# A change to a kernel

A Trainium2 kernel in Tile. Each change is traced through the code before it is run; then its result is given, and at the end why.

## The inputs

From the reference program:

~~~python
D_MODEL = 1024
BATCH = 1
SEQ = 512
DEPTH = 1
HEAD_DIM = 64
SWA_HEADS = 8
SWA_KV_HEADS = 2
SWA_WINDOW = 128
SB_HEADS = 8
BLOCK = 128
SWA_Q = SWA_HEADS * HEAD_DIM
SWA_KV = SWA_KV_HEADS * HEAD_DIM
SB_W = SB_HEADS * HEAD_DIM
MIX_WIDTH = SWA_Q + SB_W
IN_COLS = SWA_Q + 2 * SWA_KV + 3 * SB_W
PEER_HEADS = 8
PEER_KEY_DIM = 256
PEER_N_KEYS = 128
PEER_N_EXPERTS = PEER_N_KEYS * PEER_N_KEYS
PEER_TOPK = 16
PEER_BLOCK = 128
DEEPNORM_ALPHA = (2.0 * DEPTH) ** 0.25
DEEPNORM_BETA = (8.0 * DEPTH) ** -0.25
LN_EPS = 1e-5
kernel_name = "hybrid_swa_stickbreak_peer_deepnorm_adaln"
_first_inputs = setup_inputs
_narrow_inputs = setup_inputs
~~~

The reference program's inputs, by name, type and shape:

~~~text
x: float32 [1, 512, 1024]
c: float32 [1, 1024]
w_ada: float32 [1, 1024, 6144]
b_ada: float32 [1, 6144]
w_in: float32 [1, 1024, 2304]
swa_sinks: float32 [1, 8]
group_norm_a: float32 [1, 512]
group_norm_b: float32 [1, 512]
w_out: float32 [1, 1024, 1024]
ln1_g: float32 [1, 1024]
ln1_b: float32 [1, 1024]
peer_w_q: float32 [1, 1024, 2048]
peer_sub_keys: float32 [1, 8, 2, 128, 128]
peer_u: float32 [1, 16384, 1024]
peer_v: float32 [1, 16384, 1024]
ln2_g: float32 [1, 1024]
ln2_b: float32 [1, 1024]
~~~

## The kernel

This version passes the check below.

~~~python
import math
from contextlib import ExitStack
import concourse.bass as bass
import concourse.tile as tile
from concourse import mybir
from concourse._compat import with_exitstack
F32 = mybir.dt.float32
F32R = mybir.dt.float32r
BF16 = mybir.dt.bfloat16
I32 = mybir.dt.int32
U32 = mybir.dt.uint32
AF = mybir.ActivationFunctionType
OP = mybir.AluOpType
AX = mybir.AxisListType
PSUM = bass.MemoryType.PSUM
DRAM = bass.MemoryType.DRAM
P = 128
D = 1024
DC = 8
S = 512
TB = 4
HD = 64
NH = 8
NK = 128
TOPK = 16
NHP = 16
EPS = 1e-5
ALPHA = 2.0 ** 0.25
NEG = -1e30
LOWEST = -3.0e38
ND = 384
TG = 32
NTG = ND // TG
LOOK = 32
WR = 4
RING = 4
UNITS_A = 236
EARLY = 2
LATE = 5
LAST = 120
CW = 80
STAIR = [(0, 1, 16, 0), (1, 1, 8, 16), (2, 1, 5, 24), (3, 1, 4, 32),
         (4, 1, 3, 40), (5, 3, 2, 48), (8, 8, 1, 72)]
def _d(nc, name, ap, eng=None):
    pass
@with_exitstack
def tile_block(ctx, tc, xr, xT, ccol, wada, bcol, brow, wqk, wv, sinks, gncol, wout,
               ln1c, ln1r, wq, keys, u_rows, uT, v_rows, ln2r, out):
    nc = tc.nc
    V, A, G, T = nc.vector, nc.scalar, nc.gpsimd, nc.tensor
    const = ctx.enter_context(tc.tile_pool(name="const", bufs=1))
    keep = ctx.enter_context(tc.tile_pool(name="keep", bufs=1))
    dram = ctx.enter_context(tc.tile_pool(name="dram", bufs=1, space=DRAM))
    wsp = ctx.enter_context(tc.tile_pool(name="wsp", bufs=2))
    small = ctx.enter_context(tc.tile_pool(name="small", bufs=2))
    A.preload_act_table_set("natural_log_exp_and_others")
    x1_d = dram.tile([S, D], F32, name="x1_d")
    w_d = dram.tile([NTG, P, NK * TG], F32, name="w_d")
    ones = const.tile([P, P], F32, name="ones")
    V.memset(ones, 1.0)
    ident = const.tile([P, P], F32, name="ident")
    G.affine_select(out=ident, in_=ones, pattern=[[1, P]], compare_op=OP.is_equal, fill=0.0,
                    base=0, channel_multiplier=-1)
    iota = const.tile([P, NK], F32, name="iota")
    G.iota(iota, pattern=[[1, NK]], base=0, channel_multiplier=0, allow_small_or_imprecise_dtypes=True)
    iota16 = const.tile([P, P, TOPK], BF16, name="iota16")
    G.iota(iota16, pattern=[[0, P], [1, TOPK]], base=0, channel_multiplier=0, allow_small_or_imprecise_dtypes=True)
    gate2 = keep.tile([P, D], F32, name="gate2")
    def split(src, hi, lo, eng=None):
        A.activation(hi, src, AF.Copy)
        (eng or V).tensor_tensor(lo, src, hi.bitcast(F32), op=OP.subtract)
    def load_split(src, shape, tag, pool, eng=None, rawtag=None, rawbufs=None):
        raw = pool.tile(shape, F32, name=f"{tag}raw", tag=rawtag or f"{tag}raw", bufs=rawbufs)
        nc.sync.dma_start(raw, src)
        hi = pool.tile(shape, F32R, name=f"{tag}hi", tag=f"{tag}hi")
        lo = pool.tile(shape, F32R, name=f"{tag}lo", tag=f"{tag}lo")
        split(raw, hi, lo, eng)
        return hi, lo
    def rsqrt(y, var, tmp):
        v, t = tmp
        V.tensor_scalar(v, var, EPS, None, op0=OP.add)
        A.activation(y, v, AF.Ln)
        A.activation(y, y, AF.Exp, scale=-0.5)
        V.tensor_tensor(t, y, y, op=OP.mult)
        V.tensor_tensor(t, t, v, op=OP.mult)
        V.tensor_scalar(t, t, -0.5, 1.5, op0=OP.mult, op1=OP.add)
        V.tensor_tensor(y, y, t, op=OP.mult)
    def layer_norm_core(r, xn, pool, nm, eng=None):
        st = pool.tile([P, 2, 6], F32, name=f"{nm}st")
        for i in range(2):
            V.bn_stats(out=st[:, i, :], in_=r[:, i * 512:(i + 1) * 512])
        mv = pool.tile([P, 2], F32, name=f"{nm}mv")
        V.bn_aggr(out=mv, in_=st)
        rs = pool.tile([P, 1], F32, name=f"{nm}rs")
        tm = pool.tile([P, 2], F32, name=f"{nm}tm")
        rsqrt(rs, mv[:, 1:2], [tm[:, 0:1], tm[:, 1:2]])
        if eng is None:
            V.tensor_scalar(xn, r, mv[:, 0:1], rs, op0=OP.subtract, op1=OP.mult)
        else:
            nb = pool.tile([P, 1], F32, name=f"{nm}nb")
            V.scalar_tensor_tensor(nb, mv[:, 0:1], -1.0, rs, op0=OP.mult, op1=OP.mult)
            A.activation(xn, r, AF.Identity, scale=rs, bias=nb)
    with ExitStack() as front:
        fc = front.enter_context(tc.tile_pool(name="fc", bufs=1, side="right", reuse_waits="tile"))
        fa_cm = tc.tile_pool(name="fa", bufs=2, side="right")
        fa = fa_cm.__enter__()
        fw_cm = tc.tile_pool(name="fw", bufs=2)
        fw = fw_cm.__enter__()
        ps_cm = tc.tile_pool(name="psf", bufs=2, space=PSUM)
        ps = ps_cm.__enter__()
        cc = fc.tile([P, DC], F32, name="cc")
        nc.sync.dma_start(cc, ccol)
        bc = fc.tile([P, 48], F32, name="bc")
        nc.sync.dma_start(bc, bcol)
        silu = fc.tile([P, DC], F32, name="silu")
        A.activation(silu, cc, AF.Exp, scale=-1.0)
        V.tensor_scalar(silu, silu, 1.0, None, op0=OP.add)
        V.reciprocal(silu, silu)
        V.tensor_tensor(silu, silu, cc, op=OP.mult)
        adac = fc.tile([P, 48], F32, name="adac")
        def ada_acc(g):
            acc = fa.tile([P, D], F32, name="acc")
            for q in range(4):
                w = fa.tile([P, 2, D], F32, name="wa", tag="big", bufs=4)
                nc.sync.dma_start(w, wada[g, :, q * 2 * D:(q + 1) * 2 * D].rearrange("p (c n) -> p c n", c=2))
                for i in range(2):
                    dc = q * 2 + i
                    if dc == 0:
                        V.tensor_scalar(acc, w[:, i], silu[:, 0:1], None, op0=OP.mult)
                    else:
                        V.scalar_tensor_tensor(acc, w[:, i], silu[:, dc:dc + 1], acc, op0=OP.mult, op1=OP.add)
            return acc
        def ada_cols(g):
            acc = ada_acc(g)
            p = ps.tile([P, 512], F32, name="adap", tag="m", bufs=1)
            for dc in range(DC):
                T.matmul(p[:, dc:dc + 1], acc[:, dc * P:(dc + 1) * P], ones[:, 0:1], start=True, stop=True,
                         skip_group_check=True)
            V.tensor_tensor(adac[:, g * 8:g * 8 + 8], p[:, :DC], bc[:, g * 8:g * 8 + 8], op=OP.add)
        def ada_rows(g, dst, i):
            acc = ada_acc(g)
            bb = fa.tile([P, D], F32, name="bb", bufs=1)
            nc.sync.dma_start(bb, brow[i:i + 1, :].to_broadcast([P, D]))
            for h in range(2):
                p = ps.tile([P, 512], F32, name="adap", tag="m", bufs=1)
                T.matmul(p, ones, acc[:, h * 512:(h + 1) * 512], start=True, stop=True)
                V.tensor_tensor(dst[:, h * 512:(h + 1) * 512], p, bb[:, h * 512:(h + 1) * 512], op=OP.add)
        def load_w_in(i):
            return load_split(wqk[i].rearrange("p (c n) -> p c n", c=DC), [P, DC, P], "u", wsp)
        hhi = fc.tile([P, DC, S], F32R, name="hhi")
        hlo = fc.tile([P, DC, S], F32R, name="hlo")
        ada_cols(0)
        ada_cols(1)
        oT = fw.tile([P, DC, S], F32, name="oT", bufs=1)
        xts = []
        for dc in range(DC):
            xt = oT[:, dc]
            nc.sync.dma_start(xt, xT[:, dc * S:(dc + 1) * S])
            xts.append(xt)
        w0, w1 = load_w_in(0), load_w_in(1)
        sc1 = fc.tile([P, DC], F32, name="sc1")
        V.tensor_scalar(sc1, adac[:, 8:16], 1.0, None, op0=OP.add)
        for dc in range(DC):
            xt = xts[dc]
            if dc % 2:
                A.activation(xt, xt, AF.Identity, scale=sc1[:, dc:dc + 1], bias=adac[:, dc:dc + 1])
            else:
                V.tensor_scalar(xt, xt, sc1[:, dc:dc + 1], adac[:, dc:dc + 1], op0=OP.mult, op1=OP.add)
            split(xt, hhi[:, dc], hlo[:, dc])
        def proj_chunk(i, nm, w=None):
            hi, lo = w or load_w_in(i)
            p = ps.tile([P, S], F32, name="pj", tag="m", bufs=1)
            for dc in range(DC):
                for n, (a, b) in enumerate(((hi, hhi), (hi, hlo), (lo, hhi))):
                    T.matmul(p, a[:, dc], b[:, dc], start=(dc == 0 and n == 0), stop=(dc == DC - 1 and n == 2))
            o = fw.tile([P, S], F32, name=nm, tag=nm)
            A.activation(o, p, AF.Copy, scale=0.125 if nm[0] == "q" else 1.0)
            return o
        vr = fw.tile([P, TB, 640], F32, name="vr", bufs=1)
        def proj_v():
            for half in range(2):
                raw = fa.tile([P, DC, 320], F32, name="vwraw", tag="big", bufs=4)
                nc.sync.dma_start(raw, wv[:, half].rearrange("p (c n) -> p c n", c=DC))
                hi = fa.tile([P, DC, 320], F32R, name="vwhi", tag="big", bufs=4)
                lo = fa.tile([P, DC, 320], F32R, name="vwlo", tag="big", bufs=4)
                split(raw, hi, lo)
                for tb in range(TB):
                    p = ps.tile([P, S], F32, name="pj", tag="m", bufs=1)
                    t = slice(tb * P, (tb + 1) * P)
                    for dc in range(DC):
                        for n, (a, b) in enumerate(((hhi, hi), (hhi, lo), (hlo, hi))):
                            T.matmul(p[:, :320], a[:, dc, t], b[:, dc], start=(dc == 0 and n == 0),
                                     stop=(dc == DC - 1 and n == 2))
                    A.activation(vr[:, tb, half * 320:(half + 1) * 320], p[:, :320], AF.Copy)
        negtri = fw.tile([P, P], F32, name="negtri", bufs=1)
        negone = fw.tile([P, P], F32, name="negone", bufs=1)
        V.memset(negone, -1.0)
        G.affine_select(out=negtri, in_=negone, pattern=[[-1, P]], compare_op=OP.is_ge, fill=0.0,
                        base=0, channel_multiplier=1)
        ZO = {0: 0, 1: 512, 3: 896, 2: 1024}
        ZW = 1280
        def causal(t):
            v3 = t.rearrange("p (a b) -> p a b", b=512)[:, :, :P] if t.shape[1] % 512 == 0 else None
            assert v3 is not None
            G.affine_select(out=v3, in_=v3, pattern=[[0, 3], [1, P]], compare_op=OP.is_gt, fill=0.0,
                            base=0, channel_multiplier=-1)
            G.affine_select(out=t[:, 896:1024], in_=t[:, 896:1024], pattern=[[1, P]], compare_op=OP.is_gt, fill=0.0,
                            base=0, channel_multiplier=-1)
        gn = fc.tile([P, DC], F32, name="gn")
        nc.sync.dma_start(gn, gncol)
        def finish_o(o, c):
            A.activation(oT[:, c], o, AF.Copy, scale=gn[:, c:c + 1])
            g = c // 4
            if c % 4 == 0:
                A.activation(sqa[:, g], o, AF.Square)
                return
            sq = fw.tile([P, S], F32, name="sq", bufs=1)
            A.activation(sq, o, AF.Square)
            G.tensor_tensor(sqa[:, g], sqa[:, g], sq, op=OP.add)
        sqa = fw.tile([P, 2, S], F32, name="sqa", bufs=1)
        def sb_pair(j, qt, kt):
            o = ps.tile([P, S], F32, name="oacc", tag="o")
            for r in range(2):
                rs = slice(r * HD, (r + 1) * HD)
                z = ps.tile([P, 1536], F32, name="z", tag="z", bufs=1)
                for kb in range(TB):
                    n = S - kb * P
                    T.matmul(z[:, ZO[kb]:ZO[kb] + n], kt[rs, kb * P:(kb + 1) * P], qt[rs, kb * P:],
                             start=(kb != 3), stop=False, skip_group_check=True)
                e = fw.tile([P, 1536], F32, name="e", bufs=3)
                A.activation(e[:, :ZW], z[:, :ZW], AF.Abs)
                A.activation(e[:, :ZW], e[:, :ZW], AF.Exp, scale=-1.0)
                A.activation(e[:, :ZW], e[:, :ZW], AF.Ln, bias=1.0)
                sp = e
                V.scalar_tensor_tensor(sp[:, :ZW], z[:, :ZW], 0.0, e[:, :ZW], op0=OP.max, op1=OP.add)
                causal(sp)
                su = fw.tile([P, 256], F32, name="su", bufs=1)
                V.tensor_tensor(su, sp[:, 640:896], sp[:, 1024:1280], op=OP.add)
                V.tensor_tensor(su[:, P:], su[:, P:], sp[:, 896:1024], op=OP.add)
                for kb in range(TB):
                    n = S - kb * P
                    T.matmul(z[:, ZO[kb]:ZO[kb] + n], negtri, sp[:, ZO[kb]:ZO[kb] + n], start=False,
                             stop=(kb == 3), skip_group_check=True)
                    if kb == 0:
                        T.matmul(z[:, 128:256], negone, sp[:, 512:640], start=False, stop=False, skip_group_check=True)
                        T.matmul(z[:, 256:512], negone, su, start=False, stop=False, skip_group_check=True)
                        continue
                    for k2 in range(kb + 1, TB):
                        n2 = S - k2 * P
                        T.matmul(z[:, ZO[kb] + n - n2:ZO[kb] + n], negone, sp[:, ZO[k2]:ZO[k2] + n2],
                                 start=False, stop=(k2 == 3), skip_group_check=True)
                a = e
                A.activation(a[:, :ZW], z[:, :ZW], AF.Exp)
                causal(a)
                h = 2 * j + r
                for kb in range(TB):
                    n = S - kb * P
                    T.matmul(o[rs, kb * P:], vr[:, kb, 128 + h * HD:128 + (h + 1) * HD], a[:, ZO[kb]:ZO[kb] + n],
                             start=(kb == 0), stop=(kb == 3), skip_group_check=True)
            finish_o(o, 4 + j)
        sink = fw.tile([P, NH], F32, name="sink", bufs=1)
        nc.sync.dma_start(sink, sinks.to_broadcast([P, NH]))
        dist = fw.tile([P, 2 * P], F32, name="dist", bufs=1)
        G.iota(dist, pattern=[[-1, 2 * P]], base=P, channel_multiplier=1, allow_small_or_imprecise_dtypes=True)
        def swa_pair(j, qt, kt):
            prs = fw.tile([P, TB, 2, 2 * P], F32, name="prs", bufs=1)
            nm = small.tile([P, TB, 2], F32, name="nm")
            den = small.tile([P, TB, 2], F32, name="den")
            bias = fw.tile([P, 2, 2 * P], F32, name="bias", bufs=1)
            for r in range(2):
                h = j + 4 * r
                V.tensor_scalar(bias[:, r], dist, -(2.0 ** (-(h + 1.0))), None, op0=OP.mult)
            for keep_op, base, cm, st in ((OP.is_ge, P, 1, -1), (OP.is_gt, 0, -1, 1)):
                G.affine_select(out=bias, in_=bias, pattern=[[0, 2], [st, 2 * P]], compare_op=keep_op, fill=NEG,
                                base=base, channel_multiplier=cm)
            for qh in range(2):
                for r in range(2):
                    h = j + 4 * r
                    rs = slice(r * HD, (r + 1) * HD)
                    z = ps.tile([P, 2, 2 * P], F32, name="zs", tag="s")
                    for q2 in range(2):
                        qb = 2 * qh + q2
                        k0 = P if qb == 0 else 0
                        T.matmul(z[:, q2, k0:], qt[rs, qb * P:(qb + 1) * P],
                                 kt[rs, (qb - 1) * P + k0:(qb + 1) * P], start=True, stop=True, skip_group_check=True)
                    for q2 in range(2):
                        qb = 2 * qh + q2
                        k0 = P if qb == 0 else 0
                        V.tensor_tensor_reduce(out=prs[:, qb, r, k0:], in0=z[:, q2, k0:], in1=bias[:, r, k0:],
                                               scale=1.0, scalar=sink[:, h:h + 1], op0=OP.add, op1=OP.max,
                                               accum_out=nm[:, qb, r:r + 1])
            V.tensor_scalar(nm, nm, -1.0, None, op0=OP.mult)
            es = small.tile([P, TB, 2], F32, name="es")
            for r in range(2):
                h = j + 4 * r
                V.tensor_scalar(es[:, :, r], nm[:, :, r], sink[:, h:h + 1], None, op0=OP.add)
            A.activation(es, es, AF.Exp)
            for qb in range(TB):
                k0 = P if qb == 0 else 0
                for r in range(2):
                    A.activation(prs[:, qb, r, k0:], prs[:, qb, r, k0:], AF.Exp, bias=nm[:, qb, r:r + 1],
                                 accum_out=den[:, qb, r:r + 1])
            V.tensor_tensor(den, den, es, op=OP.add)
            V.reciprocal(den, den)
            for qb in range(TB):
                k0 = P if qb == 0 else 0
                for r in range(2):
                    V.tensor_scalar(prs[:, qb, r, k0:], prs[:, qb, r, k0:], den[:, qb, r:r + 1], None, op0=OP.mult)
            o = ps.tile([P, S], F32, name="oacc", tag="o")
            for r in range(2):
                blocks = [(qb, kb) for qb in range(TB) for kb in ((qb - 1, qb) if qb else (qb,))]
                for n0 in (0, 4):
                    part = blocks[n0:n0 + 4]
                    w = len(part) * P
                    pt = ps.tile([P, 512], F32, name="pt", tag="s")
                    for n, (qb, kb) in enumerate(part):
                        c0 = P if kb == qb else 0
                        T.transpose(pt[:, n * P:(n + 1) * P], prs[:, qb, r, c0:c0 + P], ident)
                    pts = fw.tile([P, 512], F32, name="pts")
                    A.activation(pts[:, :w], pt[:, :w], AF.Copy)
                    for n, (qb, kb) in enumerate(part):
                        T.matmul(o[r * HD:(r + 1) * HD, qb * P:(qb + 1) * P], vr[:, kb, r * HD:(r + 1) * HD],
                                 pts[:, n * P:(n + 1) * P], start=(n == 0 and n0 == 0), stop=(n0 == 4 and n == 2),
                                 skip_group_check=True)
            finish_o(o, j)
        gate1 = fc.tile([P, D], F32, name="gate1")
        q0, k0 = proj_chunk(0, "q", w0), proj_chunk(1, "k", w1)
        proj_v()
        ka, qa = proj_chunk(8, "ka"), proj_chunk(9, "qa")
        for j in range(4):
            sb_pair(j, q0, k0)
            if j < 3:
                q0, k0 = proj_chunk(2 * j + 2, "q"), proj_chunk(2 * j + 3, "k")
            swa_pair(j, qa, ka)
            if j < 3:
                qa = proj_chunk(10 + j, "qa")
            if j == 0:
                ada_rows(2, gate1, 0)
            elif j == 1:
                ada_cols(3)
            elif j == 2:
                ada_cols(4)
                ada_rows(5, gate2, 1)
                fa_cm.__exit__(None, None, None)
                fwo = front.enter_context(tc.tile_pool(name="fwo", bufs=1, side="right", reuse_waits="tile"))
        _d(nc, "adac", adac[:, 0:16])
        _d(nc, "gate1", gate1)
        _d(nc, "gate2", gate2)
        _d(nc, "vr", vr)
        _d(nc, "oT", oT)
        ohi, olo = hhi, hlo
        rst = fc.tile([P, 2, TB], F32, name="rst")
        rtm = fc.tile([P, 2, 2, TB], F32, name="rtm")
        p = ps.tile([P, S], F32, name="ssp", tag="m", bufs=1)
        for g in range(2):
            for tb in range(TB):
                T.matmul(p[:, 4 * g + tb:4 * g + tb + 1], sqa[:, g, tb * P:(tb + 1) * P], ones[:, 0:1], start=True,
                         stop=True, skip_group_check=True)
        A.activation(rst, p[:, :2 * TB].rearrange("p (g t) -> p g t", g=2), AF.Copy, scale=1.0 / 512)
        rsqrt(rst, rst, [rtm[:, 0], rtm[:, 1]])
        wo = [None] * DC
        def load_wo(c, pool):
            raw = wsp.tile([P, D], F32, name="uraw", tag="uraw")
            nc.sync.dma_start(raw, wout[c])
            wo[c] = (pool.tile([P, D], F32R, name=f"wohi{c}"), pool.tile([P, D], F32R, name=f"wolo{c}"))
            split(raw, *wo[c])
        ORDER = (4, 5, 6, 7, 0, 1, 2, 3)
        for c in ORDER[:6]:
            load_wo(c, fwo)
        for c in ORDER:
            split(oT[:, c], ohi[:, c], olo[:, c])
        ps_cm.__exit__(None, None, None)
        ps = front.enter_context(tc.tile_pool(name="psc", bufs=3, space=PSUM, reuse_waits="tile"))
        fw_cm.__exit__(None, None, None)
        hk = ctx.enter_context(tc.tile_pool(name="hk", bufs=1, reuse_waits="tile"))
        fo = front.enter_context(tc.tile_pool(name="fo", bufs=1, side="right", reuse_waits="tile"))
        for c in ORDER[6:]:
            load_wo(c, fo)
        h2hi = hk.tile([P, DC, S], F32R, name="h2hi")
        h2lo = hk.tile([P, DC, S], F32R, name="h2lo")
        h2row = hk.tile([P, D], F32, name="h2row")
        lng = fo.tile([P, D], F32, name="lng")
        nc.sync.dma_start(lng, ln1r[0:1, :].to_broadcast([P, D]))
        lnb = fo.tile([P, D], F32, name="lnb")
        nc.sync.dma_start(lnb, ln1r[1:2, :].to_broadcast([P, D]))
        l1c = fo.tile([P, 2 * DC], F32, name="l1c")
        nc.sync.dma_start(l1c, ln1c)
        sc2 = fo.tile([P, DC], F32, name="sc2")
        V.tensor_scalar(sc2, adac[:, 32:40], 1.0, None, op0=OP.add)
        ca = fo.tile([P, DC], F32, name="ca")
        cb = fo.tile([P, DC], F32, name="cb")
        V.tensor_tensor(ca, l1c[:, :DC], sc2, op=OP.mult)
        V.tensor_tensor(cb, l1c[:, DC:], sc2, op=OP.mult)
        V.tensor_tensor(cb, cb, adac[:, 24:32], op=OP.add)
        for tb in (1, 2, 3, 0):
            t = slice(tb * P, (tb + 1) * P)
            zg = [ps.tile([P, D], F32, name="zm") for _ in range(2)]
            for n_c, c in enumerate(ORDER):
                hi, lo = wo[c]
                for h in range(2):
                    d = slice(h * 512, (h + 1) * 512)
                    for n, (a, b) in enumerate(((ohi, hi), (ohi, lo), (olo, hi))):
                        T.matmul(zg[n_c // 4][:, d], a[:, c, t], b[:, d], start=(n_c % 4 == 0 and n == 0),
                                 stop=(n_c % 4 == 3 and n == 2), skip_group_check=True)
            xrow = fo.tile([P, D], F32, name="xrow", bufs=2)
            nc.sync.dma_start(xrow, xr[t, :])
            r = fo.tile([P, D], F32, name="r", bufs=2)
            A.activation(r, zg[0], AF.Copy, scale=rst[:, 1, tb:tb + 1])
            V.scalar_tensor_tensor(r, zg[1], rst[:, 0, tb:tb + 1], r, op0=OP.mult, op1=OP.add)
            V.tensor_tensor(r, r, gate1, op=OP.mult)
            V.scalar_tensor_tensor(r, xrow, ALPHA, r, op0=OP.mult, op1=OP.add)
            layer_norm_core(r, r, small, "l1")
            x1 = fo.tile([P, D], F32, name="x1")
            G.tensor_tensor(x1, r, lng, op=OP.mult)
            G.tensor_tensor(x1, x1, lnb, op=OP.add)
            nc.sync.dma_start(x1_d[t, :], x1)
            zt = ps.tile([P, D], F32, name="zt", bufs=1)
            h2 = fo.tile([P, DC, P], F32, name="h2")
            for c in range(DC):
                T.transpose(zt[:, c * P:(c + 1) * P], r[:, c * P:(c + 1) * P], ident)
            for c in range(DC):
                if c % 2:
                    A.activation(h2[:, c], zt[:, c * P:(c + 1) * P], AF.Identity, scale=ca[:, c:c + 1],
                                 bias=cb[:, c:c + 1])
                else:
                    V.tensor_scalar(h2[:, c], zt[:, c * P:(c + 1) * P], ca[:, c:c + 1], cb[:, c:c + 1],
                                    op0=OP.mult, op1=OP.add)
            split(h2, h2hi[:, :, t], h2lo[:, :, t])
            if tb == 0:
                zr = ps.tile([P, D], F32, name="zr", tag="zt", bufs=1)
                for c in range(DC):
                    T.transpose(zr[:, c * P:(c + 1) * P], h2[:, c], ident)
                A.activation(h2row, zr[:, :D], AF.Copy)
        _d(nc, "h2row", h2row)
        _d(nc, "h2hi", h2hi.bitcast(F32))
    mid = ctx.enter_context(tc.tile_pool(name="mid", bufs=1, reuse_waits="tile"))
    ring = ctx.enter_context(tc.tile_pool(name="ring", bufs=LOOK, reuse_waits="tile"))
    ps = ctx.enter_context(tc.tile_pool(name="psm", bufs=1, space=PSUM, reuse_waits="tile"))
    idx = mid.tile([P, P], I32, name="idx")
    hd = mid.tile([P, P], F32, name="hd")
    cf = mid.tile([P, P], F32, name="cf")
    g0k = mid.tile([P, P], F32, name="g0k")
    y0 = mid.tile([P, D], F32, name="y0")
    mw_cm = tc.tile_pool(name="mw", bufs=2, reuse_waits="tile")
    mw = mw_cm.__enter__()
    def bank(tag, nm, shape=(P, 512), bufs=None):
        return ps.tile(list(shape), F32, name=nm, tag=tag, bufs=bufs)
    kt = mw.tile([P, NHP, NK], F32, name="kt", tag="stage", bufs=2)
    nc.sync.dma_start(kt, keys.rearrange("p (a n) -> p a n", a=NHP))
    tsv = mw.tile([P, TB, NHP, TOPK], F32, name="tsv", bufs=1)
    tsi = mw.tile([P, TB, NHP, TOPK], U32, name="tsi", bufs=1)
    bsv = mw.tile([P, TB, NH, TOPK], F32, name="bsv", bufs=1)
    bsp = mw.tile([P, TB, NH, TOPK], U32, name="bsp", bufs=1)
    def top16(src, scratch, vals, idx):
        V.max(out=vals[:, 0:8], in_=src)
        V.max_index(out=idx[:, 0:8], in_max=vals[:, 0:8], in_values=src)
        V.match_replace(out=scratch, in_to_replace=vals[:, 0:8], in_values=src, imm_value=LOWEST)
        V.max(out=vals[:, 8:16], in_=scratch)
        V.max_index(out=idx[:, 8:16], in_max=vals[:, 8:16], in_values=scratch)
    stash = {}
    def u_slot(s):
        hi, lo = load_split(uT[s].rearrange("p (c n) -> p c n", c=DC), [P, DC, P], "u", wsp, G)
        p = bank("h", "ph", bufs=2)
        for dc in range(DC):
            for n, (a, b) in enumerate(((hi, h2hi), (hi, h2lo), (lo, h2hi))):
                T.matmul(p[:, :ND], a[:, dc], b[:, dc, P:], start=(dc == 0 and n == 0),
                         stop=(dc == DC - 1 and n == 2))
        st = ring.tile([P, ND], F32, name="stash")
        A.activation(st, p[:, :ND], AF.Gelu_apprx_tanh)
        stash[s] = st
    for s in range(EARLY):
        u_slot(s)
    for hp in range(NHP):
        hi, lo = load_split(wq[hp].rearrange("p (c n) -> p c n", c=DC), [P, DC, P], "u", wsp, G)
        p = bank("h", "pq", bufs=2)
        for dc in range(DC):
            for n, (a, b) in enumerate(((hi, h2hi), (hi, h2lo), (lo, h2hi))):
                T.matmul(p, a[:, dc], b[:, dc], start=(dc == 0 and n == 0), stop=(dc == DC - 1 and n == 2))
        qt = mw.tile([P, S], F32, name="qt")
        A.activation(qt, p, AF.Copy)
        p2 = bank(f"y{hp % 2}", "psc")
        for tb in range(TB):
            T.matmul(p2[:, tb * P:(tb + 1) * P], qt[:, tb * P:(tb + 1) * P], kt[:, hp], start=True, stop=True,
                     skip_group_check=True)
        sc = mw.tile([P, TB, NK], F32, name="sc")
        A.activation(sc, p2.rearrange("p (a n) -> p a n", a=TB), AF.Copy)
        for tb in range(TB):
            scr = mw.tile([P, NK], F32, name="scr")
            top16(sc[:, tb], scr, tsv[:, tb, hp], tsi[:, tb, hp])
        if hp % 2:
            h = hp // 2
            cand = mw.tile([P, TB, CW], F32, name="cand")
            G.memset(cand, LOWEST)
            for a, na, nb, o in STAIR:
                st = 8 if na == 3 else nb
                c = cand[:, :, o:o + na * st].rearrange("p t (a b) -> p t a b", b=st)[:, :, :, :nb]
                V.tensor_tensor(c, tsv[:, :, hp - 1, a:a + na, None].to_broadcast([P, TB, na, nb]),
                                tsv[:, :, hp, None, 0:nb].to_broadcast([P, TB, na, nb]), op=OP.add)
            for tb in range(TB):
                scr = mw.tile([P, CW], F32, name="scr2")
                top16(cand[:, tb], scr, bsv[:, tb, h], bsp[:, tb, h])
    def lookup(dst, sel, table):
        oh = mw.tile([P, P, TOPK], BF16, name="oh", bufs=1)
        V.tensor_tensor(oh, iota16, sel[:, :, None].to_broadcast([P, P, TOPK]), op=OP.is_equal)
        o4 = oh.rearrange("p (h k) a -> p h k a", h=NH)
        V.tensor_tensor(o4, o4, table[:, :, None, :].to_broadcast([P, NH, TOPK, TOPK]), op=OP.mult)
        w = TOPK // 2
        while w >= 1:
            o = oh[:, :, :w] if w > 1 else dst[:, :, None]
            V.tensor_tensor(o, oh[:, :, :w], oh[:, :, w:2 * w], op=OP.add)
            w //= 2
    gall = mw.tile([P, TB, NH, TOPK], F32, name="gall", bufs=1)
    V.tensor_tensor(gall, bsv, bsv[:, :, :, 0:1].to_broadcast([P, TB, NH, TOPK]), op=OP.subtract)
    A.activation(gall, gall, AF.Exp)
    def level2(tb):
        pos = bsp[:, tb].rearrange("p h k -> p (h k)")
        tmp = lambda nm, dt=F32: mw.tile([P, P], dt, name=nm, bufs=1)
        pf, m1, m2, mk, d = tmp("pf"), tmp("m1"), tmp("m2"), tmp("mk"), tmp("d")
        mi, bi = tmp("mi", U32), tmp("bi", U32)
        ab = mw.tile([P, 2, P], BF16, name="ab")
        V.tensor_copy(pf, pos)
        V.tensor_scalar(m1, pf, 16.0, None, op0=OP.is_ge)
        V.tensor_scalar(m2, pf, 72.0, None, op0=OP.is_ge)
        V.tensor_scalar(mk, m1, -8.0, 15.0, op0=OP.mult, op1=OP.add)
        V.scalar_tensor_tensor(mi, m2, -7.0, mk, op0=OP.mult, op1=OP.add)
        V.tensor_tensor(bi, pos, mi, op=OP.bitwise_and)
        V.tensor_copy(ab[:, 1], bi)
        V.tensor_tensor(d, pf, ab[:, 1], op=OP.subtract)
        V.tensor_scalar(mk, m2, 0.875, 0.125, op0=OP.mult, op1=OP.add)
        V.tensor_tensor(d, d, mk, op=OP.mult)
        V.tensor_tensor(d, d, m1, op=OP.subtract)
        V.scalar_tensor_tensor(ab[:, 0], m2, -63.0, d, op0=OP.mult, op1=OP.add)
        tib = mw.tile([P, NHP, TOPK], BF16, name="tib")
        V.tensor_copy(tib, tsi[:, tb])
        tb4 = tib.rearrange("p (h e) k -> p h e k", e=2)
        i1 = mw.tile([P, P], F32, name="i1")
        i2 = mw.tile([P, P], F32, name="i2")
        lookup(i1, ab[:, 0], tb4[:, :, 0])
        lookup(i2, ab[:, 1], tb4[:, :, 1])
        g = gall[:, tb]
        gs = mw.tile([P, NH], F32, name="gs")
        V.tensor_reduce(gs, g, axis=AX.X, op=OP.add)
        V.reciprocal(gs, gs)
        V.tensor_tensor(g, g, gs[:, :, None].to_broadcast([P, NH, TOPK]), op=OP.mult)
        _d(nc, f"i1_{tb}", i1)
        _d(nc, f"i2_{tb}", i2)
        _d(nc, f"g_{tb}", g)
        return i1, i2, g.rearrange("p h k -> p (h k)")
    groups = ND // 4
    for tb in range(1, TB):
        i1, i2, g = level2(tb)
        p = bank(f"y{tb % 2}", "ptr")
        tr = mw.tile([P, 4, P], F32, name="tr")
        for n, t in enumerate((i1, i2, g)):
            T.transpose(p[:, n * P:(n + 1) * P], t, ident)
        A.activation(tr[:, 0:3], p[:, :384].rearrange("p (a n) -> p a n", a=3), AF.Copy)
        A.activation(tr[:, 3], p[:, P:2 * P], AF.Copy, scale=-1.0)
        for tq in range(4):
            tg = (tb - 1) * 4 + tq
            stage = mw.tile([P, NK, TG], F32, name="stage", tag="stage", bufs=2)
            for t4 in range(TG // 4):
                p = bank(f"y{2 + t4 % 4}", "pw")
                t = tq * TG + t4 * 4
                o1 = mw.tile([P, 4, NK], F32, name="o1", bufs=2)
                oa = mw.tile([P, 2, NK], F32, name="oa", bufs=2)
                op = mw.tile([P, 2, NK], F32, name="op", bufs=2)
                od = mw.tile([P, NK], F32, name="od", bufs=2)
                na = 2 - t4 % 2
                o2 = [oa[:, k] for k in range(na)] + [op[:, k] for k in range(3 - na)] + [od]
                for k in range(4):
                    V.tensor_scalar(o1[:, k], iota, tr[:, 0, t + k:t + k + 1], tr[:, 2, t + k:t + k + 1],
                                    op0=OP.is_equal, op1=OP.mult)
                    if k < na:
                        A.activation(o2[k], iota, AF.Abs, bias=tr[:, 3, t + k:t + k + 1])
                    else:
                        (V if k == 3 else G).tensor_scalar(o2[k], iota, tr[:, 1, t + k:t + k + 1], None,
                                                           op0=OP.is_equal)
                A.activation(oa[:, :na], oa[:, :na], AF.Relu, scale=-1.0, bias=1.0)
                for k in range(4):
                    T.matmul(p[:, k * P:(k + 1) * P], o2[k], o1[:, k], start=True, stop=True, skip_group_check=True)
                A.activation(stage[:, :, t4 * 4:t4 * 4 + 4], p.rearrange("p (k n) -> p n k", k=4), AF.Copy)
                n = (tg * TG) // 4 + t4 + 1
                while len(stash) < EARLY + n * (LOOK - EARLY - LATE) // groups:
                    u_slot(len(stash))
            nc.sync.dma_start(w_d[tg].rearrange("p (n t) -> p n t", t=TG), stage)
    i1, i2, g0 = level2(0)
    V.scalar_tensor_tensor(idx, i1, float(NK), i2, op0=OP.mult, op1=OP.add)
    V.tensor_copy(g0k, g0)
    mw_cm.__exit__(None, None, None)
    mw = ctx.enter_context(tc.tile_pool(name="mv", bufs=2, reuse_waits="tile"))
    def gather(rows, k):
        t = mw.tile([P, D], F32, name="gat", bufs=RING)
        G.indirect_dma_start(out=t, out_offset=None, in_=rows,
                             in_offset=bass.IndirectOffsetOnAxis(ap=idx[:, k:k + 1], axis=0))
        return t
    def unit(n):
        if n < P:
            t = gather(u_rows, n)
            scr = mw.tile([P, D], F32, name="gscr", bufs=1)
            V.tensor_tensor_reduce(out=scr, in0=t, in1=h2row, scale=1.0, scalar=0.0, op0=OP.mult, op1=OP.add,
                                   accum_out=hd[:, n:n + 1])
            return
        if n == P:
            A.activation(cf, hd, AF.Gelu_apprx_tanh)
            V.tensor_tensor(cf, cf, g0k, op=OP.mult)
        k = n - P
        t = gather(v_rows, k)
        if k == 0:
            V.tensor_scalar(y0, t, cf[:, 0:1], None, op0=OP.mult)
        else:
            V.scalar_tensor_tensor(y0, t, cf[:, k:k + 1], y0, op0=OP.mult, op1=OP.add)
    ybank = [[bank(f"y{2 * b + h}", f"yb{b}{h}") for h in range(2)] for b in range(3)]
    uraw, vraw, uop, vop, gop, wts = {}, {}, {}, {}, {}, {}
    def load_u(s):
        if s < NK:
            uraw[s] = wsp.tile([P, D], F32, name="uraw", tag="uraw")
            nc.sync.dma_start(uraw[s], uT[s])
    def load_v(i):
        if i < NK:
            vraw[i] = mw.tile([P, D], F32, name="vraw", bufs=3)
            nc.sync.dma_start(vraw[i], v_rows[i * P:(i + 1) * P, :])
    def load_w(c):
        if c < NK // WR:
            w = mw.tile([P, NTG, WR, TG], F32, name="wt")
            nc.sync.dma_start(w.rearrange("p g r t -> p g (r t)"),
                              w_d[:, :, c * WR * TG:(c + 1) * WR * TG].rearrange("g p n -> p g n"))
            wts[c] = w
    def hilo(pool, shape, nm):
        return (pool.tile(shape, F32R, name=f"{nm}hi", tag=f"{nm}hi"), pool.tile(shape, F32R, name=f"{nm}lo", tag=f"{nm}lo"))
    def prep(i, units):
        units = list(units)
        gs = None
        if i < NK:
            g = mw.tile([P, NTG, TG], F32, name="gt")
            V.tensor_tensor(g, stash.pop(i).rearrange("p (a t) -> p a t", t=TG), wts[i // WR][:, :, i % WR, :], op=OP.mult)
            g = g.rearrange("p a t -> p (a t)")
            gs = gop[i] = hilo(mw, [P, ND], "g")
            A.activation(gs[0], g, AF.Copy)
        s = i + LOOK
        if s < NK:
            r = uraw.pop(s).rearrange("p (c n) -> p c n", c=DC)
            uop[s] = hilo(wsp, [P, DC, P], "u")
            split(r, *uop[s])
        if gs:
            V.tensor_tensor(gs[1], g, gs[0].bitcast(F32), op=OP.subtract)
            vop[i] = hilo(mw, [P, D], "v")
            split(vraw.pop(i), *vop[i])
        for n in units:
            unit(n)
    def u_mm(s):
        hi, lo = uop.pop(s)
        p = bank("h", "ph", bufs=2)
        for dc in range(DC):
            for n, (a, b) in enumerate(((hi, h2hi), (hi, h2lo), (lo, h2hi))):
                T.matmul(p[:, :ND], a[:, dc], b[:, dc, P:], start=(dc == 0 and n == 0),
                         stop=(dc == DC - 1 and n == 2))
        stash[s] = ring.tile([P, ND], F32, name="stash")
        return p
    def v_mm(i):
        (hi, lo), (ghi, glo) = vop.pop(i), gop.pop(i)
        for b in range(3):
            t = slice(b * P, (b + 1) * P)
            for n, (x, y) in enumerate(((ghi, hi), (ghi, lo), (glo, hi))):
                for h in range(2):
                    T.matmul(ybank[b][h], x[:, t], y[:, h * 512:(h + 1) * 512], start=(i == 0 and n == 0),
                             stop=(i == NK - 1 and n == 2))
    def units_to(i):
        if i < NK - LOOK:
            return UNITS_A * (i + 1) // (NK - LOOK)
        return min(256, UNITS_A + (256 - UNITS_A) * (i + 1 - NK + LOOK) // (LAST + 1 - NK + LOOK))
    lng = mw.tile([P, D], F32, name="lng2", bufs=1)
    nc.sync.dma_start(lng, ln2r[0:1, :].to_broadcast([P, D]))
    lnb = mw.tile([P, D], F32, name="lnb2", bufs=1)
    nc.sync.dma_start(lnb, ln2r[1:2, :].to_broadcast([P, D]))
    def finish(tb):
        t = slice(tb * P, (tb + 1) * P)
        x1 = mw.tile([P, D], F32, name="x1b", tag="gat", bufs=RING)
        nc.sync.dma_start(x1, x1_d[t, :])
        r = mw.tile([P, D], F32, name="r2", tag="gat", bufs=RING)
        if tb == 0:
            V.tensor_tensor(r, y0, gate2, op=OP.mult)
        else:
            for h in range(2):
                d = slice(h * 512, (h + 1) * 512)
                V.tensor_tensor(r[:, d], ybank[tb - 1][h], gate2[:, d], op=OP.mult)
        V.scalar_tensor_tensor(r, x1, ALPHA, r, op0=OP.mult, op1=OP.add)
        layer_norm_core(r, r, small, "l2", A)
        e = V if tb > 1 else G
        e.tensor_tensor(r, r, lng, op=OP.mult)
        e.tensor_tensor(r, r, lnb, op=OP.add)
        nc.sync.dma_start(out[t, :], r)
    while len(stash) < LOOK:
        u_slot(len(stash))
    man = tc.manual_schedule()
    man.__enter__()
    load_w(0)
    load_u(LOOK)
    load_v(0)
    load_u(LOOK + 1)
    load_v(1)
    load_v(2)
    load_w(1)
    prep(0, [])
    done = 0
    for i in range(NK):
        load_u(i + LOOK + 2)
        load_v(i + 3)
        if i % WR == WR - 1:
            load_w(i // WR + 2)
        p = u_mm(i + LOOK) if i + LOOK < NK else None
        v_mm(i)
        want = units_to(i)
        prep(i + 1, range(done, want))
        done = want
        if p is not None:
            A.activation(stash[i + LOOK], p[:, :ND], AF.Gelu_apprx_tanh)
        if i == NK - LOOK + 1:
            A.preload_act_table_set("natural_log_exp_and_others")
        if i == LAST + 1:
            finish(0)
    man.__exit__(None, None, None)
    for tb in (1, 2, 3):
        finish(tb)
def _layouts(i):
    import numpy as np
    f = {k: np.asarray(a) for k, a in i.items()}
    cc = np.ascontiguousarray
    def chunks(w):
        n = w.shape[1] // P
        return cc(w.reshape(DC, P, n, P).transpose(2, 1, 0, 3)).reshape(n, P, DC * P)
    w_in = f["w_in"][0]
    qa, ka, va = w_in[:, :512], w_in[:, 512:640], w_in[:, 640:768]
    qb, kb, vb = w_in[:, 768:1280], w_in[:, 1280:1792], w_in[:, 1792:2304]
    order = [h for j in range(4) for h in (j, j + 4)]
    cols = np.concatenate([np.arange(h * HD, (h + 1) * HD) for h in order])
    pieces = []
    for j in range(4):
        pieces += [qb[:, j * P:(j + 1) * P], kb[:, j * P:(j + 1) * P]]
    pieces += [ka, qa[:, cols]]
    wv = np.concatenate([va, vb], 1)
    rows = np.concatenate([cols, np.arange(512, 1024)])
    gn = np.concatenate([f["group_norm_a"][0], f["group_norm_b"][0]])[rows]
    x = f["x"][0]
    u = f["peer_u"][0]
    return [
        ("xr", x),
        ("xT", x.T.reshape(DC, P, S).transpose(1, 0, 2).reshape(P, DC * S)),
        ("ccol", f["c"][0].reshape(DC, P).T),
        ("wada", f["w_ada"][0].reshape(DC, P, 6, D).transpose(2, 1, 0, 3).reshape(6, P, DC * D)),
        ("bcol", f["b_ada"][0].reshape(48, P).T),
        ("brow", f["b_ada"][0].reshape(6, D)[[2, 5]]),
        ("wqk", chunks(np.concatenate(pieces, 1))),
        ("wv", wv.reshape(DC, P, 2, 320).transpose(1, 2, 0, 3).reshape(P, 2, DC * 320)),
        ("sinks", f["swa_sinks"].reshape(1, NH)),
        ("gncol", gn.reshape(DC, P).T),
        ("wout", f["w_out"][0][rows].reshape(DC, P, D)),
        ("ln1c", np.concatenate([f["ln1_g"].reshape(DC, P).T, f["ln1_b"].reshape(DC, P).T], 1)),
        ("ln1r", np.concatenate([f["ln1_g"], f["ln1_b"]], 0)),
        ("wq", chunks(f["peer_w_q"][0])),
        ("keys", f["peer_sub_keys"][0].reshape(NHP, NK, P).transpose(2, 0, 1).reshape(P, NHP * NK)),
        ("u_rows", u),
        ("uT", u.reshape(NK, P, DC, P).transpose(0, 3, 2, 1).reshape(NK, P, DC * P)),
        ("v_rows", f["peer_v"][0]),
        ("ln2r", np.concatenate([f["ln2_g"], f["ln2_b"]], 0)),
    ]
def kernel(**inputs):
    import numpy as _np
    import concourse.bacc as _bacc
    import concourse.tile as _tile
    from concourse import mybir as _mybir
    from concourse.bass_utils import run_bass_kernel_spmd as _run
    nc = _bacc.Bacc("TRN2", target_bir_lowering=False, num_devices=1)
    arrays, args = {}, []
    for name, a in _layouts(inputs):
        a = _np.ascontiguousarray(a)
        arrays[f"in_{name}_dram"] = a
        args.append(nc.dram_tensor(f"in_{name}_dram", a.shape, _mybir.dt.from_np(a.dtype), kind="ExternalInput").ap())
    out = nc.dram_tensor("out_0_dram", (S, D), F32, kind="ExternalOutput").ap()
    args.append(out)
    with _tile.TileContext(nc) as tc:
        tile_block(tc, *args)
    r = _run(nc, [arrays], core_ids=[0])
    return r.results[0]["out_0_dram"].reshape(1, S, D)
~~~

## The check

Each version is built for the chip and then run in the instruction-level simulator with its race detector on. The run must end, and the outputs must be finite and agree with the reference within bounds. A version can fail by a data race, a semaphore race, a deadlock, NaN or inf, wrong values, a read of memory that it has not written, or a refusal by the build. The simulator fills memory that was never written with NaN and refuses most reads of bytes that still belong to an earlier tile. Tile gives a tile its slot at its first write; tiles of one tag take their slots in the order in which the code first writes them, while other ready work may be reordered; a deadlock over slots is found when the kernel is built. The race detector takes semaphore waits and drains, with what follows from them, as order. Queue order serves between TensorE's matmuls and transposes, except in the row-tile case below; on another engine it does not order a compute instruction's write after an earlier compute instruction's read, whatever the distance. It also counts as data races, when nothing orders them, two engines on one PSUM bank and 32-partition quadrant, reads included; two matmuls from different row tiles of one tiling mode into one bank and quadrant; and two Pool instructions in which different Q7 cores both read or both write the same 16 partitions, the cores being counted from each operand's start partition. A wait on an engine's compute instruction covers its earlier compute instructions. Most reads of SBUF or PSUM bytes last written under another tensor's name are refused, padding included.

## Change 1, to the kernel above

~~~diff
--- before.py
+++ after.py
@@ -211,15 +211,15 @@
         def finish_o(o, c):
             A.activation(oT[:, c], o, AF.Copy, scale=gn[:, c:c + 1])
             g = c // 4
-            if c % 4 == 0:
+            if c == 0 or c == 4:
                 A.activation(sqa[:, g], o, AF.Square)
                 return
             sq = fw.tile([P, S], F32, name="sq", bufs=1)
             A.activation(sq, o, AF.Square)
             G.tensor_tensor(sqa[:, g], sqa[:, g], sq, op=OP.add)
         sqa = fw.tile([P, 2, S], F32, name="sqa", bufs=1)
-        def sb_pair(j, qt, kt):
-            o = ps.tile([P, S], F32, name="oacc", tag="o")
+        def sb_weights(qt, kt):
+            res = []
             for r in range(2):
                 rs = slice(r * HD, (r + 1) * HD)
                 z = ps.tile([P, 1536], F32, name="z", tag="z", bufs=1)
@@ -252,11 +252,16 @@
                 a = e
                 A.activation(a[:, :ZW], z[:, :ZW], AF.Exp)
                 causal(a)
-                h = 2 * j + r
-                for kb in range(TB):
-                    n = S - kb * P
-                    T.matmul(o[rs, kb * P:], vr[:, kb, 128 + h * HD:128 + (h + 1) * HD], a[:, ZO[kb]:ZO[kb] + n],
-                             start=(kb == 0), stop=(kb == 3), skip_group_check=True)
+                res.append(a)
+            return res
+        def sb_values(j, wts):
+            o = ps.tile([P, S], F32, name="oacc", tag="o")
+            for kb in range(TB):
+                n = S - kb * P
+                for r in range(2):
+                    h = 2 * j + r
+                    T.matmul(o[r * HD:(r + 1) * HD, kb * P:], vr[:, kb, 128 + h * HD:128 + (h + 1) * HD],
+                             wts[r][:, ZO[kb]:ZO[kb] + n], start=(kb == 0), stop=(kb == 3), skip_group_check=True)
             finish_o(o, 4 + j)
         sink = fw.tile([P, NH], F32, name="sink", bufs=1)
         nc.sync.dma_start(sink, sinks.to_broadcast([P, NH]))
@@ -307,42 +312,54 @@
                 for r in range(2):
                     V.tensor_scalar(prs[:, qb, r, k0:], prs[:, qb, r, k0:], den[:, qb, r:r + 1], None, op0=OP.mult)
             o = ps.tile([P, S], F32, name="oacc", tag="o")
-            for r in range(2):
-                blocks = [(qb, kb) for qb in range(TB) for kb in ((qb - 1, qb) if qb else (qb,))]
-                for n0 in (0, 4):
-                    part = blocks[n0:n0 + 4]
-                    w = len(part) * P
+            blocks = [(qb, kb) for qb in range(TB) for kb in ((qb - 1, qb) if qb else (qb,))]
+            for n0 in (0, 4):
+                part = blocks[n0:n0 + 4]
+                w = len(part) * P
+                pts = []
+                for r in range(2):
                     pt = ps.tile([P, 512], F32, name="pt", tag="s")
                     for n, (qb, kb) in enumerate(part):
                         c0 = P if kb == qb else 0
                         T.transpose(pt[:, n * P:(n + 1) * P], prs[:, qb, r, c0:c0 + P], ident)
-                    pts = fw.tile([P, 512], F32, name="pts")
-                    A.activation(pts[:, :w], pt[:, :w], AF.Copy)
-                    for n, (qb, kb) in enumerate(part):
+                    pts.append(fw.tile([P, 512], F32, name="pts"))
+                    A.activation(pts[r][:, :w], pt[:, :w], AF.Copy)
+                for n, (qb, kb) in enumerate(part):
+                    for r in range(2):
                         T.matmul(o[r * HD:(r + 1) * HD, qb * P:(qb + 1) * P], vr[:, kb, r * HD:(r + 1) * HD],
-                                 pts[:, n * P:(n + 1) * P], start=(n == 0 and n0 == 0), stop=(n0 == 4 and n == 2),
+                                 pts[r][:, n * P:(n + 1) * P], start=(n == 0 and n0 == 0), stop=(n0 == 4 and n == 2),
                                  skip_group_check=True)
             finish_o(o, j)
         gate1 = fc.tile([P, D], F32, name="gate1")
-        q0, k0 = proj_chunk(0, "q", w0), proj_chunk(1, "k", w1)
+        def sb(j, q, k):
+            with tc.high_priority():
+                return sb_weights(q, k)
+        def sbv(j, w):
+            with tc.high_priority():
+                sb_values(j, w)
+        w = sb(0, proj_chunk(0, "q", w0), proj_chunk(1, "k", w1))
         proj_v()
+        q0, k0 = proj_chunk(2, "q"), proj_chunk(3, "k")
+        sbv(0, w)
+        w = sb(1, q0, k0)
+        sbv(1, w)
+        ada_rows(2, gate1, 0)
+        q0, k0 = proj_chunk(4, "q"), proj_chunk(5, "k")
+        w = sb(2, q0, k0)
+        sbv(2, w)
         ka, qa = proj_chunk(8, "ka"), proj_chunk(9, "qa")
-        for j in range(4):
-            sb_pair(j, q0, k0)
-            if j < 3:
-                q0, k0 = proj_chunk(2 * j + 2, "q"), proj_chunk(2 * j + 3, "k")
+        swa_pair(0, qa, ka)
+        ada_cols(3)
+        q0, k0 = proj_chunk(6, "q"), proj_chunk(7, "k")
+        w = sb(3, q0, k0)
+        sbv(3, w)
+        ada_cols(4)
+        for j in range(1, 4):
+            qa = proj_chunk(9 + j, "qa")
             swa_pair(j, qa, ka)
-            if j < 3:
-                qa = proj_chunk(10 + j, "qa")
-            if j == 0:
-                ada_rows(2, gate1, 0)
-            elif j == 1:
-                ada_cols(3)
-            elif j == 2:
-                ada_cols(4)
-                ada_rows(5, gate2, 1)
-                fa_cm.__exit__(None, None, None)
-                fwo = front.enter_context(tc.tile_pool(name="fwo", bufs=1, side="right", reuse_waits="tile"))
+        ada_rows(5, gate2, 1)
+        fa_cm.__exit__(None, None, None)
+        fwo = front.enter_context(tc.tile_pool(name="fwo", bufs=1, side="right", reuse_waits="tile"))
         _d(nc, "adac", adac[:, 0:16])
         _d(nc, "gate1", gate1)
         _d(nc, "gate2", gate2)
~~~

### Trace

1. Hunks in order.
   - `finish_o`: the test becomes `c == 0 or c == 4`; it touches `sqa`.
   - `sb_pair` splits into `sb_weights` (tags `z`, `e`, `su`), which returns two `e` tiles, and `sb_values` (tag `o`, `vr`), where r becomes the inner loop.
   - `swa_pair` tail: r moves inside `n0`, with two `pt` (tag `s`) and two `pts` live together and the matmuls into `o` interleaved by r.
   - Driver: new order of stages, with `tc.high_priority()` around the stick-breaking parts; `fa` closes after the last `ada_rows`.

2. `finish_o`. c takes 4+j and j for j in 0..3, so `c % 4 == 0` and the new test agree on 0..7. Is `sqa[:, g]` set before it is added to? The code order of c is 4 (`sbv(0)`), 5, 6, 0 (`swa_pair(0)`), 7, 1, 2, 3. Half 1 is set by c=4 before 5, 6 and 7. Half 0 is set by c=0 before 1, 2 and 3. Each half is started by its Square.

3. Names. `sb_weights(qt, kt)` keeps the body up to `causal(a)`; it uses `rs`, `z`, `e`, `sp`, `su`, `kb`, and neither `j` nor `h`, which moved to `sb_values`. The parameter `wts` shadows the later dict only inside that function. The new outer `w` is not read by any nested function: `ada_acc`, `swa_pair`, `lookup` and `load_w` bind their own, and `proj_chunk` has a parameter. The arguments of `sb(0, proj_chunk(...), ...)` are evaluated before the priority block opens. Nothing is left unbound.

4. The slots of `e`, `bufs=3`. `sb(0)` writes e0 and e1, both live until `sbv(0)`. `sb(1)` writes e2 into the third slot, then e3 needs e0's slot. Can e0 be held by something that waits for e3? Its last reader is the matmul over `wts[0]` in `sbv(0)`, which needs `vr` and an `o` slot; `proj_v` needs tags `m` and `big`, not `e` or `z`. No cycle. Middle trip: `sb(2)` writes e4 and e5 after `sbv(0)` and `sbv(1)` free e1 and e2. Last: e6 takes e3's slot and e7 takes e4's, released by `sbv(1)` and `sbv(2)`, both written earlier. For `z`, `bufs=1`, r=1 waits for the Exp that reads r=0's scores, which precedes the value stage.

5. Interleaving in `sb_values`. The order is kb=0 r=0 (start), kb=0 r=1 (start), kb=1 r=0, and so on. Does the start of r=1 clear bits of r=0's open group, as both lie in one bank? r=0 writes partitions 0–63 and r=1 writes 64–127. The Trainium skill's PSUM page puts the zero region at the bank times the 32-partition quadrants written, and says groups in different quadrants of one bank are independent. So r=1 clears quadrants 2 and 3 only. kb=0 covers all 512 columns for each r, and kb=1..3 add over the columns from `kb * P`. The sums are the old ones.

6. Row tiles in that bank. `vr[:, kb, ...]` and `wts[r]` both span 128 partitions, so K is 128 and the row tile is the same for both r; only the column tile differs, 0 against 64. The same PSUM page lets different column tiles reach one bank on disjoint partitions; the forbidden case is different row tiles. The 64-row score matmuls write `z` and `zs`, where each tile has a single `rs`, and a slot's next user waits for the readers of the earlier tile. No collision here.

7. Interleaving in `swa_pair`. The blocks are (0,0), (1,0), (1,1), (2,1), (2,2), (3,2), (3,3). n0=0 takes four and n0=4 takes three. For each r, `start` is true only on (0,0). Does r=1's later start hurt r=0? Again different quadrants. (1,0) finds its bits clear in columns 128–255 and overwrites; (1,1) adds. (2,1) and (2,2) close n0=0. In n0=4, (3,2) comes first as n=1 of blocks (2,2), (3,2), (3,3)? Counting corrects this: indices 0..3 are (0,0), (1,0), (1,1), (2,1), so n0=4 holds (2,2), (3,2), (3,3). (2,2) adds to (2,1), (3,2) overwrites and (3,3) adds. All columns 0–511 are written for both r before `finish_o` reads `o`.

8. `pt` and `pts`. Two `pt` on tag `s` with 2 slots are released by their Copies. Two `pts` on 2 slots (the `fw` default) are released by the matmuls of n0=0. At n0=4 the first `pts` waits for the matmuls that read `pts[0]`; these need only the first two tiles, `vr` and `o`. Could a third `pts` be wanted before those matmuls can be issued? Both lists are full before them, so no. With `w = 384` at n0=4, reads stop at column 384. The bytes read are the bytes written. `prs[:, 0, r, 0:128]` is never read, since block (0,0) takes `c0 = P`.

9. Projections. `q` tiles come from chunks 0, 2, 4, 6 and `k` from 1, 3, 5, 7, on 2 slots each; chunk 4 takes the slot freed by `sb(0)`. `ka` is made once and lives through all `swa_pair` calls with no second `ka` tile. `qa` is 9, then `9 + j` = 10, 11, 12, matching the layout's pieces. Names starting with `q` keep the 0.125 scale. Each chunk is loaded once and paired with its own j.

10. Priority and `o`. The writing order is sbv0, sbv1, sbv2, swa0, sbv3, swa1, swa2, swa3 on two slots. Could prioritised `sbv(3)` get ahead of `swa_pair(0)` and hold what that needs? Tiles of a tag are first written in code order, so swa0 is before sbv3 and is freed by its own `finish_o`. `sq` (1 slot) follows the order c=5, 6, 7, 1, 2, 3, each freed by its Pool add. swa0 uses no `sq`. The Pool add into `sqa` is ordered as a tracked access. The body of `tc.high_priority()` is not printed; it is taken as a reordering hint.

11. `vr` and `oT`. `sb(0)` precedes `proj_v`, but reads no `vr`; the first reader is `sbv(0)`, after it. `finish_o` writes `oT[:, c]`, which earlier held `xt`; the `split` of every `xt` precedes it in code, and the projections depend on those splits.

12. Pool closing. `fa_cm.__exit__` now follows `ada_rows(5, gate2, 1)`, and nothing later uses `fa`. `fwo` opens next on the same side, before `load_wo`. `fa` is still top of the right-hand stack then. `gate1`, `adac` 24–39 and `gate2` are written before their readers. No tag grows, and PSUM remains m 1 + z 3 + s 2 + o 2 = 8 banks.

13. Weighing. No fault was followed to a failure. The riskiest new access is the start of r=1 inside r=0's open group in one bank, closed by `o[r * HD:(r + 1) * HD, ...]`, which puts the two in separate quadrants with one row tile. The remaining doubt is how the scheduler treats priority with three `e` slots. The forecast is that the version passes.

Verdict before the run: it passes the check (chance of passing: 84 in 100).

### Result

The version passed the check.

## Why change 1 passed

A near version read memory that it had not written, or went out of bounds:

~~~text
RuntimeError: Attempt to read data for sbuf tensor vr_206 (id: 35) accessed memory that's uninitialized
~~~

From that version to this one (the hunks that bear on the fault; one other is left out):

~~~diff
--- before.py
+++ after.py
@@ -219,6 +219,6 @@
             G.tensor_tensor(sqa[:, g], sqa[:, g], sq, op=OP.add)
         sqa = fw.tile([P, 2, S], F32, name="sqa", bufs=1)
-        def sb_pair(j, qt, kt):
-            o = ps.tile([P, S], F32, name="oacc", tag="o")
+        def sb_weights(qt, kt):
+            res = []
             for r in range(2):
                 rs = slice(r * HD, (r + 1) * HD)
@@ -253,9 +253,14 @@
                 A.activation(a[:, :ZW], z[:, :ZW], AF.Exp)
                 causal(a)
-                h = 2 * j + r
-                for kb in range(TB):
-                    n = S - kb * P
-                    T.matmul(o[rs, kb * P:], vr[:, kb, 128 + h * HD:128 + (h + 1) * HD], a[:, ZO[kb]:ZO[kb] + n],
-                             start=(kb == 0), stop=(kb == 3), skip_group_check=True)
+                res.append(a)
+            return res
+        def sb_values(j, wts):
+            o = ps.tile([P, S], F32, name="oacc", tag="o")
+            for kb in range(TB):
+                n = S - kb * P
+                for r in range(2):
+                    h = 2 * j + r
+                    T.matmul(o[r * HD:(r + 1) * HD, kb * P:], vr[:, kb, 128 + h * HD:128 + (h + 1) * HD],
+                             wts[r][:, ZO[kb]:ZO[kb] + n], start=(kb == 0), stop=(kb == 3), skip_group_check=True)
             finish_o(o, 4 + j)
         sink = fw.tile([P, NH], F32, name="sink", bufs=1)
@@ -308,38 +313,45 @@
                     V.tensor_scalar(prs[:, qb, r, k0:], prs[:, qb, r, k0:], den[:, qb, r:r + 1], None, op0=OP.mult)
             o = ps.tile([P, S], F32, name="oacc", tag="o")
-            for r in range(2):
-                blocks = [(qb, kb) for qb in range(TB) for kb in ((qb - 1, qb) if qb else (qb,))]
-                for n0 in (0, 4):
-                    part = blocks[n0:n0 + 4]
-                    w = len(part) * P
+            blocks = [(qb, kb) for qb in range(TB) for kb in ((qb - 1, qb) if qb else (qb,))]
+            for n0 in (0, 4):
+                part = blocks[n0:n0 + 4]
+                w = len(part) * P
+                pts = []
+                for r in range(2):
                     pt = ps.tile([P, 512], F32, name="pt", tag="s")
                     for n, (qb, kb) in enumerate(part):
                         c0 = P if kb == qb else 0
                         T.transpose(pt[:, n * P:(n + 1) * P], prs[:, qb, r, c0:c0 + P], ident)
-                    pts = fw.tile([P, 512], F32, name="pts")
-                    A.activation(pts[:, :w], pt[:, :w], AF.Copy)
-                    for n, (qb, kb) in enumerate(part):
+                    pts.append(fw.tile([P, 512], F32, name="pts"))
+                    A.activation(pts[r][:, :w], pt[:, :w], AF.Copy)
+                for n, (qb, kb) in enumerate(part):
+                    for r in range(2):
                         T.matmul(o[r * HD:(r + 1) * HD, qb * P:(qb + 1) * P], vr[:, kb, r * HD:(r + 1) * HD],
-                                 pts[:, n * P:(n + 1) * P], start=(n == 0 and n0 == 0), stop=(n0 == 4 and n == 2),
+                                 pts[r][:, n * P:(n + 1) * P], start=(n == 0 and n0 == 0), stop=(n0 == 4 and n == 2),
                                  skip_group_check=True)
             finish_o(o, j)
         gate1 = fc.tile([P, D], F32, name="gate1")
-        q0, k0 = proj_chunk(0, "q", w0), proj_chunk(1, "k", w1)
-        with tc.high_priority():
-            sb_pair(0, q0, k0)
+        def sb(j, q, k):
+            with tc.high_priority():
+                return sb_weights(q, k)
+        def sbv(j, w):
+            with tc.high_priority():
+                sb_values(j, w)
+        w = sb(0, proj_chunk(0, "q", w0), proj_chunk(1, "k", w1))
         proj_v()
         q0, k0 = proj_chunk(2, "q"), proj_chunk(3, "k")
-        with tc.high_priority():
-            sb_pair(1, q0, k0)
+        sbv(0, w)
+        w = sb(1, q0, k0)
+        sbv(1, w)
         ada_rows(2, gate1, 0)
         q0, k0 = proj_chunk(4, "q"), proj_chunk(5, "k")
-        with tc.high_priority():
-            sb_pair(2, q0, k0)
+        w = sb(2, q0, k0)
+        sbv(2, w)
         ka, qa = proj_chunk(8, "ka"), proj_chunk(9, "qa")
         swa_pair(0, qa, ka)
         ada_cols(3)
         q0, k0 = proj_chunk(6, "q"), proj_chunk(7, "k")
-        with tc.high_priority():
-            sb_pair(3, q0, k0)
+        w = sb(3, q0, k0)
+        sbv(3, w)
         ada_cols(4)
         for j in range(1, 4):
~~~

The place where it could most easily have broken is the first read of `vr`. The driver issues `w = sb(0, proj_chunk(0, "q", w0), proj_chunk(1, "k", w1))` before `proj_v()`, and `proj_v` is the only writer of `vr`. What keeps it right is the split: `sb_weights` ends at `causal(a)` and `res.append(a)` without touching `vr`, and the matmuls over `vr[:, kb, 128 + h * HD:128 + (h + 1) * HD]` stand in `sb_values`, first called by `sbv(0, w)` after `proj_v()`.

The near version called `sb_pair(0, q0, k0)` under `tc.high_priority()` before `proj_v()`. Its value matmuls therefore came in the code ahead of every write of `vr`, and the message names `vr_206` as uninitialized.

The rule comes from the message and the check: most reads of never-written memory are refused, this matmul's read of `vr` among them. Dependencies are tracked from the accesses in code order, so a read traced before its writer gets no wait on it. The original kernel was protected by `proj_v()` standing before the loop over `sb_pair`.

On a chip (not run) such a read would take whatever those SBUF bytes held.

The trace in hindsight. Step 11 decided it: "`sb(0)` precedes `proj_v`, but reads no `vr`; the first reader is `sbv(0)`, after it." The near version's message confirms that place. Step 13 ranked the start of r=1 in r=0's bank as the riskiest access, while the near version failed at the first read of `vr`. Step 7 first miscounted the second part of the blocks and corrected itself: it is (2,2), (3,2), (3,3). Recounts hold: 1 + 3 + 2 + 2 = 8 banks, and the three `e` slots serve eight tiles without a cycle. Step 10 took the unprinted body of `tc.high_priority()` as a reordering hint, which is a guess; the build settles the doubt about the `e` slots.

To carry over. When a producer call such as `proj_v()` is moved after a consumer stage, or a stage is hoisted above it, find the first read of each tile that the producer writes and check that it comes later in code order; priority does not supply a missing write.
